# A change to a kernel

A Trainium2 kernel in Tile. Each change is traced through the code before it is run; then its result is given, and at the end why.

## The reference

~~~python
import math
import jax, jax.numpy as jnp
from jax import lax
import numpy as np
D_MODEL = 1024
BATCH = 1
SEQ = 512
DEPTH = 1
N_META = 16
BLOCK_Q = 128
RMS_EPS = 1e-6
MLA_HEADS = 16
MLA_Q_RANK = 256
MLA_KV_RANK = 128
MLA_NOPE_DIM = 64
MLA_ROPE_DIM = 32
MLA_V_DIM = 64
MLA_WIDTH = MLA_HEADS * MLA_V_DIM
MLA_SCALE = 1.0 / math.sqrt(MLA_NOPE_DIM + MLA_ROPE_DIM)
ROPE_THETA = 10000.0
FOX_HEADS = 16
FOX_HEAD_DIM = 64
FOX_WIDTH = FOX_HEADS * FOX_HEAD_DIM
FOX_SCALE = 1.0 / math.sqrt(FOX_HEAD_DIM)
IN_SPLITS = (MLA_Q_RANK, MLA_KV_RANK, MLA_ROPE_DIM, MLA_WIDTH,
             FOX_WIDTH, FOX_WIDTH, FOX_WIDTH, FOX_HEADS, FOX_WIDTH,
             D_MODEL, D_MODEL)
IN_WIDTH = sum(IN_SPLITS)
kernel_name = 'hybrid_mla_fox_gated_merge'
def rmsnorm(x, g):
    xf = x.astype(jnp.float32)
    y = xf * lax.rsqrt(jnp.mean(xf * xf, axis=-1, keepdims=True) + RMS_EPS)
    return (y * g.astype(jnp.float32)).astype(x.dtype)
def rope(x, pos):
    half = x.shape[-1] // 2
    inv_freq = ROPE_THETA ** (-jnp.arange(half, dtype=jnp.float32) / half)
    ang = pos.astype(jnp.float32)[:, None] * inv_freq[None, :]
    cos, sin = jnp.cos(ang), jnp.sin(ang)
    x1 = x[..., :half].astype(jnp.float32)
    x2 = x[..., half:].astype(jnp.float32)
    return jnp.concatenate([x1 * cos - x2 * sin, x1 * sin + x2 * cos], axis=-1).astype(x.dtype)
def causal_block_attention(q, k, v, scale, cum=None):
    B, H, L, _ = q.shape
    n_real = L - N_META
    nb = n_real // BLOCK_Q
    key_pos = jnp.arange(L)
    def attend(qb, qpos, cq=None):
        s = jnp.einsum('bhqd,bhkd->bhqk', qb, k, preferred_element_type=jnp.float32) * scale
        if cq is not None:
            s = s + (cq[..., :, None] - cum[:, :, None, :])
        s = jnp.where(key_pos[None, :] <= qpos[:, None], s, -jnp.inf)
        p = jax.nn.softmax(s, axis=-1)
        return jnp.einsum('bhqk,bhkd->bhqd', p.astype(v.dtype), v)
    out_meta = attend(q[:, :, :N_META], key_pos[:N_META],
                      None if cum is None else cum[:, :, :N_META])
    def to_blocks(a):
        a = a[:, :, N_META:]
        a = a.reshape((B, H, nb, BLOCK_Q) + a.shape[3:])
        return jnp.moveaxis(a, 2, 0)
    xs = (to_blocks(q), key_pos[N_META:].reshape(nb, BLOCK_Q))
    if cum is not None:
        xs = xs + (to_blocks(cum),)
    out_real = lax.map(lambda args: attend(*args), xs)
    out_real = jnp.moveaxis(out_real, 0, 2).reshape(B, H, n_real, v.shape[-1])
    return jnp.concatenate([out_meta, out_real], axis=2)
def setup_inputs(seed: int = 0) -> dict:
    key = jax.random.key(seed)
    ks = jax.random.split(key, 13)
    f32 = jnp.float32
    def gain(k, n):
        return 1.0 + 0.1 * jax.random.normal(k, (DEPTH, n), f32)
    def dense(k, fan_in, fan_out):
        return jax.random.normal(k, (DEPTH, fan_in, fan_out), f32) * fan_in ** -0.5
    return {
        'x': jax.random.normal(ks[0], (BATCH, SEQ, D_MODEL), f32),
        'meta_tokens': jax.random.normal(ks[1], (N_META, D_MODEL), f32),
        'pre_norm_g': gain(ks[2], D_MODEL),
        'w_in': dense(ks[3], D_MODEL, IN_WIDTH),
        'fox_forget_b': jax.random.uniform(ks[4], (DEPTH, FOX_HEADS), f32, 1.0, 4.0),
        'mla_q_norm_g': gain(ks[5], MLA_Q_RANK),
        'mla_kv_norm_g': gain(ks[6], MLA_KV_RANK),
        'w_uq': dense(ks[7], MLA_Q_RANK, MLA_HEADS * (MLA_NOPE_DIM + MLA_ROPE_DIM)),
        'w_ukv': dense(ks[8], MLA_KV_RANK, MLA_HEADS * (MLA_NOPE_DIM + MLA_V_DIM)),
        'w_br_mla': dense(ks[9], MLA_WIDTH, D_MODEL),
        'w_br_fox': dense(ks[10], FOX_WIDTH, D_MODEL),
        'w_out': dense(ks[11], D_MODEL, D_MODEL),
        'post_norm_g': gain(ks[12], D_MODEL),
    }
def reference(x, meta_tokens, pre_norm_g, w_in, fox_forget_b, mla_q_norm_g, mla_kv_norm_g,
              w_uq, w_ukv, w_br_mla, w_br_fox, w_out, post_norm_g):
    B, S, D = x.shape
    L = S + N_META
    pos = jnp.arange(L)
    h = jnp.concatenate([jnp.broadcast_to(meta_tokens[None].astype(x.dtype), (B, N_META, D)), x], axis=1)
    split_idx = np.cumsum(IN_SPLITS)[:-1].tolist()
    def fox_heads(t):
        return t.reshape(B, L, FOX_HEADS, FOX_HEAD_DIM).transpose(0, 2, 1, 3)
    for l in range(DEPTH):
        u = rmsnorm(h, pre_norm_g[l])
        proj = u @ w_in[l]
        (cq, ckv, k_pe_raw, z_mla, fq, fk, fv, f_logit, z_fox, gate_a, gate_b) = jnp.split(proj, split_idx, axis=-1)
        q = (rmsnorm(cq, mla_q_norm_g[l]) @ w_uq[l]).reshape(B, L, MLA_HEADS, MLA_NOPE_DIM + MLA_ROPE_DIM).transpose(0, 2, 1, 3)
        kv = (rmsnorm(ckv, mla_kv_norm_g[l]) @ w_ukv[l]).reshape(B, L, MLA_HEADS, MLA_NOPE_DIM + MLA_V_DIM).transpose(0, 2, 1, 3)
        q_nope, q_pe = q[..., :MLA_NOPE_DIM], q[..., MLA_NOPE_DIM:]
        k_nope, v_mla = kv[..., :MLA_NOPE_DIM], kv[..., MLA_NOPE_DIM:]
        k_pe = rope(k_pe_raw, pos)[:, None]
        q_m = jnp.concatenate([q_nope, rope(q_pe, pos)], axis=-1)
        k_m = jnp.concatenate([k_nope, jnp.broadcast_to(k_pe, (B, MLA_HEADS, L, MLA_ROPE_DIM))], axis=-1)
        o_mla = causal_block_attention(q_m, k_m, v_mla, MLA_SCALE)
        o_mla = o_mla.transpose(0, 2, 1, 3).reshape(B, L, MLA_WIDTH)
        y_mla = (o_mla * jax.nn.silu(z_mla)) @ w_br_mla[l]
        log_f = jax.nn.log_sigmoid((f_logit + fox_forget_b[l]).astype(jnp.float32)).transpose(0, 2, 1)
        cum = jnp.cumsum(log_f, axis=-1)
        o_fox = causal_block_attention(fox_heads(fq), fox_heads(fk), fox_heads(fv), FOX_SCALE, cum)
        o_fox = o_fox.transpose(0, 2, 1, 3).reshape(B, L, FOX_WIDTH)
        y_fox = (o_fox * jax.nn.silu(z_fox)) @ w_br_fox[l]
        mixed = (jax.nn.sigmoid(gate_a) * y_mla + jax.nn.sigmoid(gate_b) * y_fox) @ w_out[l]
        h = h + rmsnorm(mixed, post_norm_g[l])
    return h[:, N_META:]
_drawn_inputs = setup_inputs
def setup_inputs(seed=0):
    import zlib
    import numpy as np
    out = dict(_drawn_inputs(seed))
    spreads = {}
    factors = {}
    for name, (base, spread) in spreads.items():
        noise = np.random.default_rng([zlib.crc32(name.encode()), seed]).standard_normal(out[name].shape)
        drawn = base * np.exp(spread * noise) if base else spread * noise
        out[name] = __import__('jax').numpy.asarray(drawn.astype(out[name].dtype))
    for name, factor in factors.items():
        out[name] = (out[name] * factor).astype(out[name].dtype)
    return out
~~~

## The kernel

This version passes the check below. Parts that the changes do not touch are left out, as marked.

~~~python
import math
from contextlib import ExitStack, nullcontext
import numpy as np
import concourse.bass as bass
import concourse.tile as tile
from concourse import mybir
from concourse.masks import make_identity
from concourse._compat import with_exitstack
F32 = mybir.dt.float32
F32R = mybir.dt.float32r
F16 = mybir.dt.float16
BF16 = mybir.dt.bfloat16
I32 = mybir.dt.int32
AF = mybir.ActivationFunctionType
ALU = mybir.AluOpType
AX = mybir.AxisListType
PSUM = bass.MemoryType.PSUM
DRAM = bass.MemoryType.DRAM
D = 1024
S = 512
META = 16
L = S + META
NH = 16
KD = D // 128
EPS = 1e-6
R_Q = 256
R_KV = 128
NOPE = 64
ROPE = 32
HD = 64
THETA = 10000.0
# ... lines 32 to 38 stand in the diff
SF_STEP = 272
PN_STEP = 5
# ... lines 41 to 46 stand in the diff
def block_kernel(ctx: ExitStack, tc: tile.TileContext, x, meta_tokens, pre_norm_g, w_in, fox_forget_b,
                 mla_q_norm_g, mla_kv_norm_g, w_uq, w_ukv, w_br_mla, w_br_fox, w_out, post_norm_g,
                 rope_tok, rope_pe, out):
# ... lines 50 to 52 left out
    win = w_in[0].rearrange("(k p) f -> p k f", p=128)
# ... lines 54 to 57 left out
    const = ctx.enter_context(tc.tile_pool(name="const", bufs=1))
    dram = ctx.enter_context(tc.tile_pool(name="dram", bufs=1, space=DRAM))
    ident = const.tile([128, 128], F32, tag="ident", name="ident")
    make_identity(nc, ident)
# ... lines 62 to 69 stand in the diff
    qpe_dram = dram.tile([NH, 2, 2, 16, S], F32, tag="qpedram", name="qpe_dram")
    wp = ctx.enter_context(tc.tile_pool(name="wp", bufs=3))
    UP = 16
    uid = [0]
    written, sums_out = [False], []
    behind, lead, exps, held, first, halved, lowered = [], [], [], [], [], {}, {}
    def dma(out, src, start=None):
        with tc.issue_after(sums_out[0]) if written[0] and sums_out else nullcontext():
            ins = (start or nc.sync.dma_start)(out=out, in_=src)
        if written[0]:
            tc.keep_in_program_order(ins)
        return ins.ins
    def mm(*a, **k):
        nc.tensor.matmul(*a, **k)
    def tps(*a):
# ... lines 85 to 94 stand in the diff
            dims = src.shape[1:]
            w = int(np.prod(dims))
            names = "abcd"[: len(dims)]
            pat = f"p ({' '.join(names)}) -> p {' '.join(names)}"
            rv = raw[:, n : n + w].rearrange(pat, **{c: d for c, d in zip(names, dims)})
            dma(rv, src)
            parts.append((n, w))
            n += w
        return u, raw, parts, n
    low = [nc.gpsimd]
    def room_of(u, up=0):
        w = wp.tile([128, 2112], F32R, tag="w", name=f"w{u}")
        return [w[:, o + up : o + up + 1024] for o in (0, 1024)]
    def wsplit(ld, up=0):
        u, raw, parts, n = ld
        wh, wl = room_of(u, up)
        with tc.issue_after(behind[0]) if behind else nullcontext(), tc.high_priority(offset=first[0]) if first else nullcontext():
# ... lines 112 to 117 left out
    def weights(srcs, wrap, up=0):
        st = {}
        def load():
            if "l" not in st:
                st["l"] = wload(srcs())
        def get():
            load()
# ... lines 125 to 130 stand in the diff
    def passes(ps, wh, wl, ah, al, nk, sl):
        n = 0
        for k in range(nk):
            for w, a in ((wh, ah), (wh, al), (wl, ah)):
                mm(ps, w(k), a(k)[:, sl], start=(n == 0), stop=(n == 3 * nk - 1))
                n += 1
    thp = ctx.enter_context(tc.tile_pool(name="thp", bufs=5, side="right"))
    cctx = ExitStack()
    cqk = cctx.enter_context(tc.tile_pool(name="cqk", bufs=1))
    cTh, cTl = (cqk.tile([128, 3, ROW + L - META], F32R, tag=n, name=n)[:, :, ROW - META :] for n in ("cTh", "cTl"))
    accp = ctx.enter_context(tc.tile_pool(name="accp", bufs=3, space=PSUM))
    def acc(name):
        return accp.tile([128, 512], F32, tag="acc", name=name)
    ths = {}
# ... lines 145 to 150 stand in the diff
            return True
        for i, sl in enumerate(sls):
            n = sl.stop - sl.start
            for k in range(nk):
                def fn(i=i, sl=sl, k=k, n=n):
                    if "b" not in st:
# ... lines 157 to 162 stand in the diff
                    (wh, wl), (ah, al) = st["w"], act(k)
                    for q, (w, a) in enumerate(((wh, ah), (wh, al), (wl, ah))):
                        mm(ps, w(k), a[:, sl], start=(k == 0 and q == 0), stop=(k == nk - 1 and q == 2))
                    if k == nk - 1:
                        done(i, ps)
                out.append((3 * n / 2.4, fn))
# ... lines 169 to 186 stand in the diff
    fctx = ExitStack()
    hlp = fctx.enter_context(tc.tile_pool(name="hlp", bufs=2))
    fx = fctx.enter_context(tc.tile_pool(name="fx", bufs=1))
# ... lines 190 to 196 stand in the diff
            hl = hls[key]
# ... lines 198 to 211 stand in the diff
        pa1 = ph.enter_context(tc.tile_pool(name="pa1", bufs=1))
        pal = lctx.enter_context(tc.tile_pool(name="pal", bufs=1, side="right"))
        ppt = ph.enter_context(tc.tile_pool(name="ppt", bufs=2, space=PSUM))
        pps = ph.enter_context(tc.tile_pool(name="pps", bufs=2, space=PSUM, side="right"))
# ... lines 216 to 230 left out
        g8 = pa1.tile([KD, 128], F32, tag="g8", name="g8")
        nc.sync.dma_start(g8, pre_norm_g[0].rearrange("(k p) -> k p", p=128))
        gcol = pa1.tile([128, KD], F32, tag="gcol", name="gcol")
# ... lines 234 to 250 left out
        gq = pa1.tile([128, R_Q + R_KV], F32, tag="gq", name="gq")
        nc.sync.dma_start(gq[:, 0:R_Q], mla_q_norm_g[0:1].broadcast_to([128, R_Q]))
        nc.sync.dma_start(gq[:, R_Q:], mla_kv_norm_g[0:1].broadcast_to([128, R_KV]))
        rt = pa1.tile([128, 5, 4, 16], F32, tag="rt", name="rt")
        nc.sync.dma_start(rt, rope_tok)
        fb = pa1.tile([NH, 1], F32, tag="fb", name="fb")
# ... lines 257 to 266 stand in the diff
            ht = hts[t]
            hn = hns[t] = pa.tile([128, D], F32, tag="hn", name=f"hn{t}", bufs=3)
            st1 = sts[t] = pa.tile([128, 16], F32, tag="st1", name=f"st1_{t}")
            if t == 0:
                for i, sl in enumerate(halves):
# ... lines 272 to 284 left out
        def turn(t, which=range(2)):
            rows = 128 if t < 4 else META
            for half in which:
                pt = acc(f"pt{t}_{half}").rearrange("p (a b) -> p a b", a=4) if t in (1, 4) else \
                    ppt.tile([128, 4, 128], F32, tag="pt", name=f"pt{t}_{half}")
                pts0[t, half] = pt
                for kk in range(4):
                    k = 4 * half + kk
                    tps(pt[:, kk, :rows], hns[t][:rows, 128 * k : 128 * k + 128], ident[:rows, :rows])
        def turned(t, lo, ks, pin):
# ... lines 295 to 303 stand in the diff
        def turned_all(t):
            rows, d0 = (128, META + 128 * t) if t < 4 else (META, 0)
            for half in range(2):
                um = pa.tile([128, 4, 16], F32, tag="um", name=f"um{t}_{half}")
                ks, ts = slice(4 * half, 4 * half + 4), slice(d0, d0 + rows)
                nc.vector.tensor_tensor(out=um, in0=pts0[t, half][:, :, :rows], op=ALU.mult,
# ... lines 310 to 315 stand in the diff
            if t not in psms:
                psms[t] = acc("psm4") if t == 4 else pps.tile([128, 512], F32, tag="psm", name=f"psm{t}")
            rows = 128 if t < 4 else META
            ts = slice(d0, d0 + rows)
            for k in ks:
# ... lines 321 to 324 left out
        def back(t):
            rows, d0, q0 = (128, META + 128 * t, 0) if t < 4 else (META, 0, R_Q)
            psm = psms[t]
            sm = pa.tile([128, NSM], F32, tag="sm", name=f"sm{t}")
            st2 = pa.tile([128, 16], F32, tag="st2", name=f"st2_{t}")
# ... lines 330 to 336 stand in the diff
                for cs in range(2):
                    nc.vector.tensor_tensor(out=tm[i][:rows, cs], in0=psm[:rows, k0 + 16 * i : k0 + 16 * i + 16],
                                            in1=rt[:rows, t, 2 * i + cs], op=ALU.mult)
# ... lines 340 to 346 stand in the diff
            return sm
        def latent(t, sm):
            rows, d0, q0 = (128, META + 128 * t, 0) if t < 4 else (META, 0, R_Q)
            k0 = R_Q + R_KV
            pc = pps.tile([128, 4, 128], F32, tag="pc", name=f"pc{t}", bufs=1)
# ... lines 352 to 364 left out
        pin = tc.keep_in_program_order
        free = lambda ins: ins
        spun = acc("spun")
        for _ in range(10):
            mm(spun, KP[1][:, 0:128], KP[1][:, 0:512], start=True, stop=True)
        gps = ppt.tile([128, 4, 128], F32, tag="pt", name="gps")
# ... lines 371 to 377 stand in the diff
        squares(1, pin)
        scaled(1, pin)
        for c in range(3):
            pin(small_hi(c, nc.gpsimd.tensor_copy))
        turned(0, 0, range(KD), pin)
# ... lines 383 to 388 left out
        pin(small_hi(3, nc.scalar.copy))
        small(0, (1,), range(2))
        small(0, (0, 1), range(2, 6))
        small(1, (0, 1), range(6))
        small(0, (0, 1), range(6, KD))
# ... lines 394 to 399 stand in the diff
        scaled(4, pin)
        squares(3, pin)
        scaled(3, pin)
        small(0, (2,))
        sms = {0: back(0)}
        turn(2)
        turn(4)
# ... lines 407 to 435 stand in the diff
        nc.scalar.activation(fa[:, 0], fa[:, 0], AF.Exp, scale=-1.0)
        nc.scalar.activation(fa[:, 0], fa[:, 0], AF.Ln, bias=1.0)
        nc.gpsimd.tensor_scalar(out=fa[:, 1], in0=fT, scalar1=-1.0 / SC_FOX, scalar2=0.0, op0=ALU.mult, op1=ALU.max)
        nc.vector.scalar_tensor_tensor(out=fa[:, 1], in0=fa[:, 0], scalar=1.0 / SC_FOX, in1=fa[:, 1], op0=ALU.mult, op1=ALU.add)
        run(qk[7:])
        with tc.issue_after(lowered[("k", 1, 0), 1]):
            nc.vector.tensor_tensor_scan(out=fa[:, 0], data0=fa[:, 1], data1=fa[:, 2], initial=0.0, op0=ALU.add,
                                         op1=ALU.add)
# ... lines 444 to 466 stand in the diff
            return lambda name: stp.tile([128, 512], F32, tag=tag, name=name)
        def ov_bank(name):
            return ovp.tile([128, 512], F32, tag="ov", name=name)
        def two(tag):
            return lambda name: bank(tag + name[-1])(name)
        keybank[0] = lambda name: bank("b0")(name) if name[-1] == "0" else acc(name)
        cb = [[thp.tile([128, L], F32, tag="th", name=f"cb{n}{h}") for h in range(2)] for n in "pm"]
# ... lines 474 to 479 left out
        ptt = ac.tile([128, 18, 512], F16, tag="pt", name="pt")
# ... lines 481 to 486 left out
        gT = []
# ... lines 488 to 493 left out
            def load():
                if not ld:
                    ld.append(wload([wuq[:, :, 192 * pr : 192 * pr + 192], wukv[:, 256 * pr : 256 * pr + 256]]))
# ... lines 497 to 517 left out
            def room():
                if g == 0:
                    return [ptt[:, 8 * n : 8 * n + 8].rearrange("p a b -> p (a b)").bitcast(F32).rearrange("p (c s) -> p c s", c=4)
                            for n in range(2)]
                return gT[0][:, 4:8], gT[1][:, 4:8]
# ... lines 523 to 565 left out
        def k_mla(pr):
            return unit(f"mk{pr}", lambda: by_k(mw[pr][2], 1), ckv_act, 1, ALLT, hl_done(("k", 0, pr), L, HALF), two("b"))
        vsc = {}
        def v_unit(br, pr):
            st = {}
            if br == 0:
# ... lines 572 to 578 stand in the diff
                    st["ps"] = ps
                sc = st["sc"]
                nc.vector.tensor_reduce(out=sc[:, i : i + 1], in_=ps, op=ALU.max, axis=AX.X, apply_absolute_value=True)
                if i == 0:
                    return
                nc.vector.tensor_scalar(out=sc[:, 2:3], in0=sc[:, 0:1], scalar1=sc[:, 1:2], scalar2=None, op0=ALU.max)
                nc.vector.tensor_single_scalar(out=sc[:, 2:3].bitcast(I32), in_=sc[:, 2:3].bitcast(I32),
                                               scalar=0x7F800000, op=ALU.bitwise_and)
# ... lines 587 to 593 stand in the diff
                parts = [(vh[:, 0, 64 : 64 + META], lead, vh[:, 0, 0:META])]
                for q, p in enumerate((st["ps"][:, META:], ps)):
                    p = p.rearrange("p (j c) -> p j c", c=128)
                    hi, lo = (vh[:, 4 * q + 1 : 4 * q + 5].rearrange("p (j l) c -> p j l c", l=2)[:, :, l] for l in range(2))
                    nc.scalar.activation(hi, p, AF.Copy, scale=sc[:, 3:4])
# ... lines 599 to 620 stand in the diff
            nm_ = f"{br}{pr}"
            q, k = hls["q", br, pr], hls["k", br, pr]
            def sets(h, b, c0, w):
                hs = slice(64 * h, 64 * h + 64)
                qs, ks = slice(128 * b, 128 * b + 128), slice(c0, c0 + w)
# ... lines 626 to 734 left out
            def values():
                po = ov_bank(f"ov{nm_}")
                ph = [po[64 * h : 64 * h + 64] for h in range(2)]
                for h in range(2):
                    mm(ph[h], vps[br][0:80, 0, 64 * h : 64 * h + 64], pts[h][0:80, 0], start=True, stop=False)
                for j in range(4):
                    for i, (v, p) in enumerate(((0, 0), (0, 1), (1, 0))):
# ... lines 742 to 748 stand in the diff
            written[0] = True
            for x in range(2):
                store0(x, a, b)
# ... lines 752 to 768 left out
        def feed(br, pr):
            q = (q_mla, q_fox)[br](pr)
            k = (k_mla, k_fox)[br](pr)
            v, vts[br, pr] = v_unit(br, pr)
# ... lines 773 to 780 stand in the diff
        g = gate_unit()
        opening = pe0 + v + [(0, in_order)] + g[:4]
        begun = g[4:]
        fills = []
        for si, (br, pr) in enumerate(stages):
# ... lines 786 to 791 left out
            elif not last:
                fill = vts[br, pr] + q + k[:KD] + v + k[KD:]
            else:
                g = gate_unit()
                fill = vts[br, pr] + g + gate_unit() + gate_unit()
            if si == 5:
                pe, rest1, _ = pe_unit(1)
# ... lines 799 to 805 stand in the diff
        for r in (64, 32, 96):
            nc.sync.dma_start(f32(KP[0][r : r + ROPE]), f32(KP[0][0:ROPE]))
# ... lines 808 to 815 stand in the diff
        behind.clear()
        late = []
        for si, (br, pr) in enumerate(stages):
            last = si + 1 == len(stages)
            sc, n0, n1, va = attention(br, pr)
            fill = fills[si]
# ... lines 822 to 838 left out
            else:
# ... lines 840 to 844 left out
                run(fill[3:5])
                if si == 1:
                    behind[:] = exps[:1]
                if si == 2:
                    behind.clear()
# ... lines 850 to 860 stand in the diff
                        fill[17][1].prep()
                if br:
                    behind[:] = [halved[("k", 1, pr), 1]]
                run(fill[11:12])
# ... lines 865 to 873 left out
                run(fill[12:])
            written[0] = False
            if si == 1:
                behind[:] = [halved[("k", 1, 1), 0]]
            late = [va]
# ... lines 879 to 884 stand in the diff
    with ExitStack() as mg:
        mg.enter_context(tc.manual_schedule(engines={mybir.EngineType.PE}))
        m1 = mg.enter_context(tc.tile_pool(name="m1", bufs=1, side="right"))
        mgg = ExitStack()
        m2 = mgg.enter_context(tc.tile_pool(name="m2", bufs=1))
        HK = KD // 2
        gh, gl = (m2.tile([128, KD, S], F32R, tag=n, name=n) for n in ("gh", "gl"))
        thx[0] = mgg.enter_context(tc.tile_pool(name="thx", bufs=2))
        sp = mgg.enter_context(tc.tile_pool(name="sp", bufs=5, space=PSUM))
        tb = [m1.tile([128, HK, 512], F32, tag=f"tb{n}", name=f"tb{n}") for n in range(4)]
# ... lines 895 to 902 stand in the diff
                split_lo(nc.vector, gl[:, k], gT[br][:, k], gh[:, k])
        def py(i, br):
            def get():
                return by_k(wunit([wbr[br][:, :, 128 * i : 128 * i + 128]])[0], KD)
            def done(_, ps):
# ... lines 908 to 929 left out
        lo_, up = slice(0, 256), slice(256, 512)
# ... lines 931 to 939 left out
        def pair_py(i, br):
# ... lines 941 to 944 left out
            X, Y, Z = (sp.tile([128, 512], F32, tag="s", name=f"{n}{i}{br}")[:, 0:256] for n in "xyz")
# ... lines 946 to 973 left out
            t2 = take(b11)
            prod(X, A11, w11, True, False)
            nc.scalar.copy(c11, X)
# ... lines 977 to 982 stand in the diff
            nc.scalar.copy(c12, X)
            w22 = take(b22)
# ... lines 985 to 994 left out
            closed[i] = gated(c21, th1, up, X, False).ins
        closed = {}
        pairs = [pair_py(i, 1) for i in range(HK)]
        with tc.issue_after(normed[0]):
            split_to(A11, g11)
# ... lines 1000 to 1023 stand in the diff
                    for half in range(2):
                        k0 = HK * q + 2 * half
                        nc.sync.dma_start(tb[n][:, 2 * half : 2 * half + 2], wout[:, k0 : k0 + 2, 512 * c : 512 * c + 512])
            with tc.issue_after(closed[i]):
                for n in ((), (0,), (1,), (2, 3))[i]:
                    for half in range(2):
# ... lines 1030 to 1038 stand in the diff
                    ssum(slice({4: 0, 5: 2, 7: 3}[n], {4: 2, 5: 3, 7: 4}[n]))
        nc.scalar.activation(eps_t[0:1, 0:1], ths[PAIRED[-1], 0][0:1, 0:1], AF.Square)
        nc.scalar.activation(eps_t[0:1, 0:1], eps_t[0:1, 0:1], AF.Sqrt)
# ... lines 1042 to 1047 left out
        jk = op5.tile([128, 512], F32, tag="po", name="jk")
# ... lines 1049 to 1065 left out
        pin = tc.keep_in_program_order
        def block(ps, a, t0, w, c, r, first, last, cs=slice(0, 512)):
# ... lines 1068 to 1080 left out
        def squares_of(src, t, n, w=512):
# ... lines 1082 to 1085 left out
        def scaled_g(t, sl, src=None):
# ... lines 1087 to 1094 left out
        X, Z = ([op5.tile([128, 512], F32, tag="po", name=f"{n}{r}") for r in range(2)] for n in "xz")
        Y = [acc(f"y{r}") for r in range(2)]
# ... lines 1097 to 1143 left out
    half = ROPE // 2
    inv = np.float32(THETA) ** (-np.arange(half, dtype=np.float32) / np.float32(half))
# ... lines 1146 to 1173 left out
~~~

## The check

Each version is built for the chip and then run in the instruction-level simulator with its race detector on. The run must end, and the outputs must be finite and agree with the reference within bounds. A version can fail by a data race, a semaphore race, a deadlock, NaN or inf, wrong values, a read of memory that it has not written, or a refusal by the build. The simulator fills memory that was never written with NaN and refuses most reads of bytes that still belong to an earlier tile. Tile gives a tile its slot at its first write; tiles of one tag take their slots in the order in which the code first writes them, while other ready work may be reordered; a deadlock over slots is found when the kernel is built.

## Change 1, to the kernel above

~~~diff
--- before.py
+++ after.py
@@ -32,7 +32,7 @@
 O_CQ, O_ZM, O_FQ, O_FK, O_FV, O_F, O_ZF, O_GA, O_GB = 0, 416, 1440, 2464, 3488, 4512, 4528, 5552, 6576
 NSM = R_Q + R_KV + ROPE + NH
 SC_MLA = 1.0 / math.sqrt(NOPE + ROPE)
-SC_FOX = 1.0 / math.sqrt(HD)
+SC_FOX = 4.0 / math.sqrt(HD)
 NEG = -1.0e30
 PSCALE = 512.0
 GRP = ((0, 1, 2), (3,))
@@ -41,6 +41,7 @@
 HALF = 272
 CUT = 240
 ROW = 64
+ROW16 = 32
 def f32(ap):
     return ap.bitcast(F32)
 @with_exitstack
@@ -62,8 +63,11 @@
     eps_t = const.tile([128, 32], F32, tag="eps", name="eps_t")
     nc.gpsimd.memset(eps_t[:, 0:1], EPS)
     nc.gpsimd.memset(eps_t[:, 1:2], 4.0 * EPS)
-    uT0 = [const.tile([128, KD, ROW + L - META], F32R, tag=n, name=n) for n in ("uTh", "uTl")]
-    uTh, uTl = (t[:, :, ROW - META :] for t in uT0)
+    uTh, uTl = [const.tile([128, KD, L], F32R, tag=f"token{n}", name=n) for n in ("uTh", "uTl")]
+    hTh, hTl = (const.tile([128, KD, ROW16 + L - META], F16, tag=f"token{n}", name=n)[:, :, ROW16 - META :] for n in ("hTh", "hTl"))
+    spread = const.tile([128, 128], BF16, tag="spread", name="spread")
+    nc.gpsimd.memset(spread, 2.0 ** -14)
+    su = const.tile([128, 16], F32, tag="su", name="su")
     padp = ctx.enter_context(tc.tile_pool(name="padp", bufs=1, side="right"))
     pad = padp.tile([128, 40], F32, tag="pad", name="pad")
     c_dram = dram.tile([NH, L], F32, tag="cdram", name="c_dram")
@@ -85,10 +89,17 @@
         nc.tensor.transpose(*a)
     def split_lo(eng, lo, src, hi):
         return eng.tensor_tensor(out=lo, in0=src, in1=f32(hi), op=ALU.subtract)
-    def wload(srcs):
+    loads, more = [0], [None]
+    def wload(srcs, room=None):
         uid[0] += 1
         u = uid[0]
-        raw = wp.tile([128, 1024], F32, tag="wraw", name=f"wraw{u}")
+        loads[0] += 1
+        if room is not None:
+            raw = room()
+        elif more[0] is not None and loads[0] % 5 > 2:
+            raw = more[0].tile([128, 1024], F32, tag="wraw2", name=f"wraw{u}")
+        else:
+            raw = wp.tile([128, 1024], F32, tag="wraw", name=f"wraw{u}")
         n = 0
         parts = []
         for src in srcs:
@@ -125,6 +136,63 @@
             return wrap(wsplit(st["l"], up))
         get.load = load
         return get
+    scp = ctx.enter_context(tc.tile_pool(name="scp", bufs=6))
+    scale_bank = [None]
+    def scales(ws):
+        st = {}
+        def peak(j):
+            raw = ws[j].load()[1]
+            if "sc" not in st:
+                st["sc"] = scp.tile([128, 16], F32, tag="sc", name=f"sc{ws[0].src and uid[0]}")
+            mp = st["sc"][:, 0:1].bitcast(BF16)[:, j : j + 1]
+            nc.vector.tensor_reduce(out=mp, in_=raw, op=ALU.max, axis=AX.X, apply_absolute_value=True)
+        def run_():
+            if "done" in st:
+                return
+            st["done"] = True
+            for w in ws:
+                w.peak()
+            sc, n = st["sc"], len(ws)
+            ps = scale_bank[0](f"scale{uid[0]}")[:, 0:n]
+            mm(ps, spread, sc[:, 0:1].bitcast(BF16)[:, 0:n], start=True, stop=True)
+            t, inv, r = (sc[:, o : o + n] for o in (2, 4, 6))
+            nc.vector.tensor_scalar(out=t.bitcast(I32), in0=ps.bitcast(I32), scalar1=0x7F800000, scalar2=0x00800000,
+                                    op0=ALU.bitwise_and, op1=ALU.bitwise_or)
+            nc.vector.reciprocal(inv, t)
+            nc.gpsimd.tensor_scalar(out=r, in0=t, scalar1=su[:, 5:6], scalar2=1.0, op0=ALU.mult, op1=ALU.mult)
+            for j, w in enumerate(ws):
+                w.s, w.r = inv[:, j : j + 1], r[:, j : j + 1]
+        for j, w in enumerate(ws):
+            w.scale, w.at = run_, j
+            w.lift = lambda j=j: peak(j)
+    class Halved:
+        def __init__(self, src, room=None):
+            self.src, self.room, self.ld, self.seen, self.scale = src, room, None, False, None
+        def load(self):
+            if self.ld is None:
+                self.ld = wload([self.src()], self.room)
+            return self.ld
+        def peak(self):
+            if not self.seen:
+                self.seen = True
+                self.lift()
+        def __call__(self):
+            if self.scale is None:
+                scales([self])
+            self.scale()
+            u, raw, parts, n = self.ld
+            room = wp.tile([128, 2112], F32R, tag="w", name=f"w{u}")
+            hi, lo = (room.bitcast(F16)[:, o : o + 1024] for o in (0, 1024))
+            with tc.issue_after(behind[0]) if behind else nullcontext(), tc.high_priority(offset=first[0]) if first else nullcontext():
+                nc.scalar.activation(hi, raw, AF.Copy, scale=self.s)
+            with tc.issue_after(held[0]) if held else nullcontext():
+                if low[0] is nc.vector:
+                    nc.vector.scalar_tensor_tensor(out=lo, in0=raw, scalar=self.s, in1=hi, op0=ALU.mult, op1=ALU.subtract)
+                else:
+                    whole_ = f32(room[:, 1024:2048])
+                    nc.gpsimd.tensor_scalar(out=whole_, in0=raw, scalar1=self.s, scalar2=1.0, op0=ALU.mult, op1=ALU.mult)
+                    nc.gpsimd.tensor_tensor(out=lo, in0=whole_, in1=hi, op=ALU.subtract)
+            return by_k((hi, lo), KD)
     def by_k(part, nk):
         h, l = (t.rearrange("p (k f) -> p k f", k=nk) for t in part)
         return (lambda k: h[:, k, :]), (lambda k: l[:, k, :])
@@ -145,6 +213,7 @@
     def unit(name, getw, act, nk, sls, done, banks=None):
         st = {}
         out = []
+        middle = min(4, nk - 1)
         def prep():
             if "w" not in st:
                 st["w"] = getw()
@@ -157,6 +226,9 @@
                         st["b"] = prep()
                         for load in getattr(out[0][1], "nxt", ()):
                             load()
+                    if k == middle and not i:
+                        for job in getattr(out[0][1], "jobs", ()):
+                            job()
                     if k == 0:
                         st["ps"] = (banks or acc)(f"{name}{i}")
                     ps = st["ps"][:, :n]
@@ -169,18 +241,20 @@
         out[0][1].prep = prep
         if hasattr(getw, "load"):
             out[0][1].load = getw.load
+        if isinstance(getw, Halved):
+            out[0][1].halved = getw
         return out
     keybank = [None]
     REAL = [slice(META, L)]
     ALLT = [slice(0, HALF), slice(HALF, L)]
     def u_act(k):
-        return uTh[:, k, :], uTl[:, k, :]
+        return hTh[:, k, :], hTl[:, k, :]
     def cq_act(k):
         return cTh[:, k, :], cTl[:, k, :]
     def ckv_act(k):
         return cTh[:, 2, :], cTl[:, 2, :]
-    def win_w(off, i, up=0):
-        return weights(lambda: [win[:, :, off + 128 * i : off + 128 * i + 128]], lambda w: by_k(w[0], KD), up)
+    def win_w(off, i, room=None):
+        return Halved(lambda: win[:, :, off + 128 * i : off + 128 * i + 128], room)
     def run(steps):
         for _, fn in steps:
             fn()
@@ -190,7 +264,7 @@
     KP = [fx.tile([128, L], F32R, tag=n, name=n) for n in ("KPH", "KPL")]
     nc.vector.memset(f32(KP[1]), 0.0)
     hls = {}
-    def hl_done(key, n, w):
+    def hl_done(key, n, w, getw=None):
         def done(i, ps):
             if i == 0:
                 hls[key] = hlp.tile([128, 2, n], F32R, tag=f"hl{key[0]}", name="hl" + "".join(map(str, key)))
@@ -198,14 +272,18 @@
             o = w * i
             w_ = min(w, n - o)
             with tc.high_priority(offset=30), tc.issue_after(normed[0]) if key == ("q", 0, 0) else nullcontext():
-                halved[key, i] = nc.scalar.copy(hl[:, 0, o : o + w_], ps).ins
+                hi, lo = hl[:, 0, o : o + w_], hl[:, 1, o : o + w_]
+                halved[key, i] = (nc.scalar.activation(hi, ps, AF.Copy, scale=getw.r) if getw else nc.scalar.copy(hi, ps)).ins
             with tc.high_priority(offset=30):
-                lowered[key, i] = split_lo(nc.vector, hl[:, 1, o : o + w_], ps, hl[:, 0, o : o + w_]).ins
+                lowered[key, i] = (nc.vector.scalar_tensor_tensor(out=lo, in0=ps, scalar=getw.r, in1=f32(hi), op0=ALU.mult,
+                                                                  op1=ALU.subtract) if getw else split_lo(nc.vector, lo, ps, hi)).ins
         return done
     def q_fox(pr):
-        return unit(f"fq{pr}", win_w(O_FQ, pr), u_act, KD, REAL, hl_done(("q", 1, pr), S, S))
+        w = win_w(O_FQ, pr)
+        return unit(f"fq{pr}", w, u_act, KD, REAL, hl_done(("q", 1, pr), S, S, w))
     def k_fox(pr):
-        return unit(f"fk{pr}", win_w(O_FK, pr, UP), u_act, KD, ALLT, hl_done(("k", 1, pr), L, HALF), keybank[0])
+        w = win_w(O_FK, pr)
+        return unit(f"fk{pr}", w, u_act, KD, ALLT, hl_done(("k", 1, pr), L, HALF, w), keybank[0])
     lctx = ExitStack()
     with ExitStack() as ph:
         pa = ph.enter_context(tc.tile_pool(name="pa", bufs=2))
@@ -257,10 +335,11 @@
         nc.sync.dma_start(fb, fox_forget_b.rearrange("a h -> h a"))
         fa = pal.tile([NH, 3, L], F32, tag="fa", name="fa")
         nc.gpsimd.memset(fa[:, 2], 0.0)
-        fT = pal.tile([NH, L], F32, tag="fT", name="fT")
+        fT = thp.tile([128, L], F32, tag="th", name="fT")[0:NH]
         def rstd(dst, ss, n, epsc, rows, pin=lambda ins: ins):
             pin(nc.scalar.activation(dst, ss, AF.Sqrt, bias=eps_t[:rows, epsc : epsc + 1], scale=1.0 / n))
             pin(nc.vector.reciprocal(dst, dst))
+        nc.vector.tensor_reduce(out=su[0:KD, 8:9].bitcast(BF16)[:, 0:1], in_=g8, op=ALU.max, axis=AX.X, apply_absolute_value=True)
         hns, sts, pts0, squared = {}, {}, {}, {}
         def squares(t, pin):
             rows = 128 if t < 4 else META
@@ -295,9 +374,9 @@
             rows, d0 = (128, META + 128 * t) if t < 4 else (META, 0)
             for k in ks:
                 src = pts0[t, k // 4][:, k % 4, :rows]
-                hi, gk = uTh[:, k, d0 : d0 + rows], gcol[:, k : k + 1]
+                hi, gk = (uTh if t < 2 else hTh)[:, k, d0 : d0 + rows], gcol[:, k : k + 1]
                 if lo:
-                    pin(nc.vector.scalar_tensor_tensor(out=uTl[:, k, d0 : d0 + rows], in0=src, scalar=gk, in1=f32(hi),
+                    pin(nc.vector.scalar_tensor_tensor(out=uTl[:, k, d0 : d0 + rows], in0=src, scalar=gk, in1=f32(hi) if t < 2 else hi,
                                                        op0=ALU.mult, op1=ALU.subtract))
                 else:
                     pin(nc.scalar.activation(hi, src, AF.Copy, scale=gk))
@@ -310,6 +389,20 @@
                                         in1=gcol[:, ks].unsqueeze(2).broadcast_to([128, 4, rows]))
                 nc.scalar.copy(uTh[:, ks, ts], um)
                 split_lo(nc.vector, uTl[:, ks, ts], um, uTh[:, ks, ts])
+                nc.gpsimd.tensor_copy(hTh[:, ks, ts], um)
+                nc.gpsimd.tensor_tensor(out=hTl[:, ks, ts], in0=um, in1=hTh[:, ks, ts], op=ALU.subtract)
+        def widened(t, half, lo):
+            ks, ts = slice(4 * half, 4 * half + 4), slice(META + 128 * t, META + 128 * t + 128)
+            if lo:
+                nc.gpsimd.tensor_copy(hTl[:, ks, ts], f32(uTl[:, ks, ts]))
+            else:
+                nc.gpsimd.tensor_copy(uTh[:, ks, ts], hTh[:, ks, ts])
+        def narrowed(t):
+            ts = slice(META + 128 * t, META + 128 * t + 128)
+            rest = pa.tile([128, D], F32, tag="hn", name=f"rest{t}", bufs=3).rearrange("p (k s) -> p k s", k=KD)
+            nc.gpsimd.tensor_copy(hTh[:, :, ts], f32(uTh[:, :, ts]))
+            nc.gpsimd.tensor_tensor(out=rest, in0=f32(uTh[:, :, ts]), in1=hTh[:, :, ts], op=ALU.subtract)
+            nc.gpsimd.tensor_tensor(out=hTl[:, :, ts], in0=rest, in1=f32(uTl[:, :, ts]), op=ALU.add)
         psms = {}
         def small(t, which, ks=range(KD)):
             d0, q0 = (META + 128 * t, 0) if t < 4 else (0, R_Q)
@@ -330,7 +423,7 @@
             k0 = R_Q + R_KV
             both = [(a, b, i) for a, b, i in ((0, R_Q, 0), (R_Q, k0, 1)) if a >= q0]
             for a, b, i in both:
-                squared[t] = nc.scalar.activation(sm[:rows, a:b], psm[:rows, a:b], AF.Square, scale=(b - a) ** -0.5,
+                squared[t] = nc.scalar.activation(sm[:rows, a:b], psm[:rows, a:b], AF.Square, scale=su[:rows, 3 + i : 4 + i],
                                                   accum_out=st2[:rows, i : i + 1]).ins
             tm = [pa.tile([128, 2, 16], F32, tag="tm", name=f"tm{t}"), psm[:, NSM : NSM + 32].rearrange("p (c f) -> p c f", c=2)]
             for i in range(2):
@@ -340,7 +433,7 @@
             nc.vector.tensor_tensor(out=sm[:rows, k0 : k0 + 32].rearrange("p (a b) -> p a b", a=2), in0=tm[0][:rows],
                                     in1=tm[1][:rows], op=ALU.add)
             rstd(st2[:rows, 2 + both[0][2] : 4], st2[:rows, both[0][2] : 2], 1, 0, rows)
-            nc.scalar.copy(sm[:rows, k0 + 32 :], psm[:rows, k0 + 32 : NSM])
+            nc.scalar.activation(sm[:rows, k0 + 32 :], psm[:rows, k0 + 32 : NSM], AF.Copy, scale=su[:rows, 1:2])
             for a, b, i in both:
                 nc.vector.scalar_tensor_tensor(out=sm[:rows, a:b], in0=psm[:rows, a:b], scalar=st2[:rows, 2 + i : 3 + i],
                                                in1=gq[:rows, a:b], op0=ALU.mult, op1=ALU.mult)
@@ -371,7 +464,14 @@
         tps(gps[:, 0, 0:KD], g8, ident[0:KD, 0:KD])
         squares(0, pin)
         scaled(0, pin)
-        pin(nc.vector.tensor_copy(gcol, gps[:, 0, 0:KD]))
+        mm(gps[:, 1, 0:1], spread[0:KD], su[0:KD, 8:9].bitcast(BF16)[:, 0:1], start=True, stop=True)
+        pin(nc.vector.tensor_single_scalar(out=su[:, 0:1].bitcast(I32), in_=gps[:, 1, 0:1].bitcast(I32), scalar=0x7F800000,
+                                           op=ALU.bitwise_and))
+        pin(nc.vector.tensor_scalar(out=su[:, 1:2], in0=su[:, 0:1], scalar1=2.0 ** -100, scalar2=32.0, op0=ALU.max, op1=ALU.mult))
+        pin(nc.vector.reciprocal(su[:, 2:3], su[:, 1:2]))
+        pin(nc.vector.tensor_scalar(out=gcol, in0=gps[:, 0, 0:KD], scalar1=su[:, 2:3], scalar2=None, op0=ALU.mult))
+        for c, f in ((3, R_Q ** -0.5), (4, R_KV ** -0.5), (5, 0.5)):
+            nc.gpsimd.tensor_scalar(out=su[:, c : c + 1], in0=su[:, 1:2], scalar1=f, scalar2=None, op0=ALU.mult)
         turn(0)
         for _ in range(4):
             mm(spun, KP[1][:, 0:128], KP[1][:, 0:512], start=True, stop=True)
@@ -394,6 +494,8 @@
         small(1, (0, 1), range(6, KD))
         for c in (1, 2, 3):
             pin(small_lo(c, nc.vector))
+        nc.gpsimd.tensor_scalar(out=rt, in0=rt, scalar1=su[:, 1:2], scalar2=1.0, op0=ALU.mult, op1=ALU.mult)
+        nc.gpsimd.tensor_scalar(out=gq, in0=gq, scalar1=su[:, 1:2], scalar2=1.0, op0=ALU.mult, op1=ALU.mult)
         squares(2, pin)
         scaled(2, pin)
         squares(4, pin)
@@ -407,29 +509,44 @@
         small(1, (2,))
         turned_all(4)
         turned(2, 0, range(KD), free)
+        for half in range(2):
+            widened(2, half, 0)
         turned(2, 1, range(KD), free)
         sms[1] = back(1)
+        narrowed(0)
+        narrowed(1)
         three, first_half, second_half = (0, 1, 2), range(KD // 2), range(KD // 2, KD)
         small(4, three)
         sms[4] = back(4)
         latent(0, sms[0])
         turn(3, (0,))
         turned(3, 0, first_half, free)
+        widened(3, 0, 0)
         turned(3, 1, first_half, free)
         small(2, three, first_half)
         turn(3, (1,))
         turned(3, 0, second_half, free)
+        widened(3, 1, 0)
         turned(3, 1, second_half, free)
+        qk = q_fox(0) + k_fox(0)
+        fq_, fk_ = (fn.halved for _, fn in qk if hasattr(fn, "halved"))
+        scales([fq_, fk_])
         latent(1, sms[1])
         small(2, three, second_half)
+        scale_bank[0] = lambda name: ppt.tile([128, 4, 128], F32, tag="pt", name=name)[:, 0]
+        fq_.scale()
+        for t in (2, 3):
+            for half in range(2):
+                widened(t, half, 1)
+        behind[:] = [squared[1]]
+        qk[0][1].prep()
         sms[2] = back(2)
         small(3, three, first_half)
         latent(4, sms[4])
         small(3, three, second_half)
         sms[3] = back(3)
         latent(2, sms[2])
-        qk = q_fox(0) + k_fox(0)
-        behind[:] = [squared[1]]
+        qk[8][1].prep()
         run(qk[:7])
         latent(3, sms[3])
         nc.scalar.activation(fa[:, 0], fT, AF.Abs)
@@ -444,23 +561,25 @@
         with tc.issue_after(halved[("k", 1, 0), 1]):
             nc.scalar.activation(pad[0:1, 0:1], eps_t[0:1, 0:1], AF.Exp)
         nc.sync.dma_start(c_dram, fa[:, 0])
-    gctx = ctx.enter_context(ExitStack())
+    scale_bank[0] = acc
     PAIRED = [i + 4 * j for i in range(4) for j in range(2)]
     gates = [(i, br) for br in (1, 0) for i in PAIRED]
     thx = [None]
-    def gate_unit():
+    def gate_unit(room=None):
         i, br = gates.pop(0)
+        w = win_w((O_GA, O_GB)[br], i, room)
         def done(_, ps):
             if len(ths) % 7 > 4:
                 ths[i, br] = thx[0].tile([128, S], F32, tag="thx", name=f"th{i}{br}")
             else:
                 ths[i, br] = thp.tile([128, L], F32, tag="th", name=f"th{i}{br}")[:, 0:S]
-            nc.scalar.activation(ths[i, br], ps, AF.Tanh, scale=0.5)
-        return unit(f"pg{i}{br}", win_w((O_GA, O_GB)[br], i), u_act, KD, REAL, done)
+            nc.scalar.activation(ths[i, br], ps, AF.Tanh, scale=w.r)
+        return unit(f"pg{i}{br}", w, u_act, KD, REAL, done)
     with ExitStack() as att:
         att.enter_context(tc.manual_schedule(engines={mybir.EngineType.PE}))
         ac = att.enter_context(tc.tile_pool(name="ac", bufs=1))
         aw = att.enter_context(tc.tile_pool(name="aw", bufs=2))
+        more[0] = att.enter_context(tc.tile_pool(name="wx", bufs=2))
         stp = att.enter_context(tc.tile_pool(name="stp", bufs=1, space=PSUM))
         ovp = att.enter_context(tc.tile_pool(name="ovp", bufs=1, space=PSUM))
         def bank(tag):
@@ -572,7 +691,7 @@
                 get = lambda: by_k(mw[pr][3], 1)
                 nk, act = 1, ckv_act
             else:
-                get, nk, act = win_w(O_FV, pr, UP), KD, u_act
+                get, nk, act = win_w(O_FV, pr), KD, u_act
             def done(i, ps):
                 if i == 0:
                     st["sc"] = aw.tile([128, 16], F32, tag="vsc", name=f"vsc{br}{pr}", bufs=4)
@@ -587,7 +706,11 @@
                 nc.vector.tensor_scalar(out=sc[:, 2:3], in0=sc[:, 2:3], scalar1=2.0 ** -100, scalar2=2.0 ** -14,
                                         op0=ALU.max, op1=ALU.mult)
                 nc.vector.reciprocal(sc[:, 3:4], sc[:, 2:3])
-                nc.gpsimd.tensor_scalar(out=sc[:, 4:5], in0=sc[:, 2:3], scalar1=0.5 / PSCALE, scalar2=None, op0=ALU.mult)
+                if br:
+                    nc.gpsimd.tensor_scalar(out=sc[:, 4:5], in0=sc[:, 2:3], scalar1=get.r, scalar2=2.0 / PSCALE, op0=ALU.mult,
+                                            op1=ALU.mult)
+                else:
+                    nc.gpsimd.tensor_scalar(out=sc[:, 4:5], in0=sc[:, 2:3], scalar1=1.0 / PSCALE, scalar2=None, op0=ALU.mult)
                 lead = st["ps"][:, 0:META]
                 nc.scalar.activation(vh[:, 0, 0:64].rearrange("p (r c) -> p r c", c=32)[:, :, 0:META],
                                      lead.unsqueeze(1).broadcast_to([128, 2, META]), AF.Copy, scale=sc[:, 3:4])
@@ -599,22 +722,25 @@
                     parts.append((lo, p, hi))
                 for lo, p, hi in parts:
                     nc.vector.scalar_tensor_tensor(out=lo, in0=p, scalar=sc[:, 3:4], in1=hi, op0=ALU.mult, op1=ALU.subtract)
-                vsc[br, pr] = sc[:, 4:5]
+                vsc[br, pr] = sc
             def tr():
                 dma(vps[br], vh.rearrange("p t c -> p (t c)"), nc.sync.dma_start_transpose)
             return unit(f"v{br}{pr}", get, act, nk, ALLT, done, two("c")), [(0, tr)]
         sils = {}
         def z_unit(br, pr):
+            w = win_w((O_ZM, O_ZF)[br], pr)
             def done(i, pz):
                 sil = aw.tile([128, S], F32, tag="sil", name=f"sil{br}{pr}")
                 with tc.high_priority(offset=60), nullcontext() if pr or not br else tc.issue_after(normed[0]):
-                    ins = nc.scalar.activation(sil, pz, AF.Tanh, scale=0.5)
+                    ins = nc.scalar.activation(sil, pz, AF.Tanh, scale=w.r)
                     nc.vector.scalar_tensor_tensor(out=sil, in0=sil, scalar=1.0, in1=pz, op0=ALU.add, op1=ALU.mult)
                 if written[0] and not br:
                     behind.append(ins.ins)
                 sils[br, pr] = sil
+                sc = vsc[br, pr]
+                nc.gpsimd.tensor_scalar(out=sc[:, 5:6], in0=w.r, scalar1=sc[:, 4:5], scalar2=1.0, op0=ALU.mult, op1=ALU.mult)
             room = ov_bank if br and not pr else None
-            return unit(f"z{br}{pr}", win_w((O_ZM, O_ZF)[br], pr), u_act, KD, REAL, done, room)
+            return unit(f"z{br}{pr}", w, u_act, KD, REAL, done, room)
         def attention(br, pr):
             scale = (SC_MLA, SC_FOX)[br]
             three_first = (br, pr) == stages[0]
@@ -742,7 +868,7 @@
                         for h in range(2):
                             mm(ph[h][:, 128 * j :], vps[br][:, 1 + 2 * j + v, 64 * h : 64 * h + 64], pts[h][:, 1 + 2 * j + p, 128 * j :], start=False,
                                stop=(j == 3 and i == 2))
-                nc.vector.scalar_tensor_tensor(out=gT[br][:, pr, :], in0=po, scalar=vsc[br, pr], in1=sils[br, pr],
+                nc.vector.scalar_tensor_tensor(out=gT[br][:, pr, :], in0=po, scalar=vsc[br, pr][:, 5:6], in1=sils[br, pr],
                                                op0=ALU.mult, op1=ALU.mult)
             return scores, norm(0), norm(1), values
         def stores(a, b):
@@ -773,8 +899,12 @@
             return q, k, v
         def ahead(steps):
             fns = [fn for _, fn in steps if hasattr(fn, "load")]
+            ws = [fn.halved for fn in fns if hasattr(fn, "halved")]
+            for n in range(0, len(ws), 2):
+                scales(ws[n : n + 2])
             for n, fn in enumerate(fns):
-                fn.nxt = [f.load for f in fns[n + 1 : n + 4]]
+                fn.nxt = [f.halved.peak if hasattr(f, "halved") else f.load for f in fns[n + 1 : n + 5]]
+                fn.jobs = [f.halved.scale for f in fns[n + 1 : n + 3] if hasattr(f, "halved")] + [f.prep for f in fns[n + 1 : n + 3]]
         v, vts[1, 0] = v_unit(1, 0)
         pe0, rest0, store0 = pe_unit(0)
         pe_rest = [(0, lambda x=x: rest0(x)) for x in range(2)]
@@ -799,7 +929,8 @@
                 fill[17:17] = pe
             fills.append(fill)
         tail = gate_unit()
-        ahead(opening + sum(fills, []) + tail)
+        after = [gate_unit() for _ in range(2)]
+        ahead(opening + sum(fills, []) + tail + sum(after, []))
         run(pe0)
         sums_out[:] = bias(0)
         behind.clear()
@@ -808,8 +939,7 @@
         nc.sync.dma_start(f32(KP[1][64 : 64 + ROPE]), f32(KP[1][0:ROPE]))
         masked_bias()
         lctx.close()
-        gpool = gctx.enter_context(tc.tile_pool(name="gpool", bufs=1, side="right"))
-        gT += [gpool.tile([128, KD, S], F32, tag=n, name=n) for n in ("gT0", "gT1")]
+        gT += [const.tile([128, KD, S], F32, tag=f"tokenuT{n}", name=f"gT{i}") for i, n in enumerate("hl")]
         run(opening[len(pe0) : -4])
         behind[:] = [halved[("k", 1, 0), 1]]
         run(opening[-4:])
@@ -850,11 +980,11 @@
                 n0()
                 if pr and not (br or last):
                     bias(pr + 1)
-                run(fill[5:9])
                 if si == 1:
                     low[0] = nc.vector
                     fill[9][1].prep()
                     low[0] = nc.gpsimd
+                run(fill[5:9])
                 run(fill[9:11])
                 if si == 1:
                     with tc.high_priority(offset=60):
@@ -879,6 +1009,7 @@
         run(tail[:4])
         va()
         run(tail[4:])
+    more[0] = None
     fctx.close()
     cctx.close()
     low[0] = nc.vector
@@ -895,8 +1026,14 @@
         a1 = [m1.tile([128, HK, 256], F32R, tag=n, name=n) for n in ("a1h", "a1l")]
         a2 = [m1.tile([128, HK, S], F32R, tag=n, name=n) for n in ("a2h", "a2l")]
         mx = gT[0]
-        sh, sl = ([t.rearrange("p k s -> p (k s)")[:, 1024 * j : 1024 * j + 1024].rearrange("p (k s) -> p k s", k=HK)
-                   for j in range(4)] for t in uT0)
+        sh, sl = [], []
+        def spare_room(n, dt):
+            return m1.tile([128, 1024], dt, tag=f"room{n}", name=f"room{n}_{uid[0]}")
+        def sum_rooms():
+            for n in "hl":
+                t = const.tile([128, 2, 1024], F32R, tag=f"tokenhT{n}", name=f"sums{n}")
+                sh.extend(t[:, j].rearrange("p (k s) -> p k s", k=HK) for j in range(2))
+            sl.extend(spare_room(n, F32R).rearrange("p (k s) -> p k s", k=HK) for n in range(4))
         def halved_g(br):
             for k in range(KD):
                 nc.scalar.copy(gh[:, k], gT[br][:, k])
@@ -977,6 +1114,7 @@
             w21 = take(b21)
             prod(Z, S1, t1, True, False)
             nc.scalar.copy(c22, Z)
+            yield "half"
             t3 = take(b12)
             comb(b21, b21, b11)
             prod(X, S2, t2, False, False)
@@ -1000,24 +1138,34 @@
             split_to(A22, g22)
             comb(g22, g21, g22, ALU.add)
             split_to(S1, g22)
-        run(gate_unit())
+        run(after[0])
         next(pairs[0])
         with tc.issue_after(normed[0]):
             comb(g21, g11, g21)
             comb(g11, g22, g11)
             split_to(S2, g11)
         next(pairs[0])
-        run(gate_unit())
+        run(after[1])
         with tc.issue_after(normed[0]):
             split_to(A12, g12)
             comb(g12, g12, g11)
             split_to(S3, g21)
             split_to(S4, g12)
+        def bank_s(name):
+            return sp.tile([128, 512], F32, tag="s", name=name)
+        scale_bank[0] = bank_s
+        later = [gate_unit(lambda n=n: spare_room(n % 4, F32)) for n in range(len(gates))]
+        lws = [u[0][1].halved for u in later]
+        for n in range(0, len(lws), 2):
+            scales(lws[n : n + 2])
         for i in range(HK):
-            for _ in pairs[i]:
-                pass
+            for w in lws[2 * i : 2 * i + 2]:
+                w.peak()
+            for at in pairs[i]:
+                if at:
+                    lws[2 * i].scale()
             for half in range(2):
-                run(gate_unit())
+                run(later[2 * i + half])
                 held.clear()
             if i == 0:
                 for n, (q, c) in enumerate(((0, 0), (0, 1), (1, 1), (1, 0))):
@@ -1030,9 +1178,12 @@
                         tsum(n, half)
         halved_g(0)
         for n, i in enumerate(PAIRED):
+            if not n:
+                lws[-1].scale()
             py(i, 0)
-            if gates:
-                run(gate_unit())
+            if not n:
+                run(later[-1])
+                sum_rooms()
             elif n >= 4:
                 done = n // 2 if n < 7 else HK
                 if n in (4, 5, 7):
~~~

### Trace

1. The hunks in order.
- `SC_FOX` is four times larger. `ROW16=32` is new.
- `uTh/uTl` become const tiles [128,8,528] F32R, tags `tokenuTh/l`. `hTh/hTl` are F16, width 544, sliced from 16. `spread` (bf16) and `su` are new.
- `wload` gains `room` and the second tag `wraw2`.
- `scales` and `Halved` are new (tag `sc`, 6 slots).
- `unit` gains `jobs`. `u_act` returns `hTh/hTl`. `win_w` returns `Halved`.
- `hl_done` scales by `getw.r`. `fT` moves to tag `th`.
- `turned`, `turned_all`, `widened`, `narrowed` move data between the two copies of u.
- `back`, `gcol`, `rt`, `gq` take `su` factors.
- The gate, v, z and value scales change. `ahead` prepares two units in front. `after` is new.
- `gT` takes the `tokenuT*` slots; `gpool` goes.
- The merge phase gets `room0..3`, `sum_rooms` and `later`.

2. Scale of u. `spread` is 2^-14, and the matmul sums 8 row maxima of about 1.3, giving 10·2^-14. The mask `0x7F800000` keeps 2^-11. Then `su1 = 2^-6`, `su2 = 64`, and `gcol` is 64g. A normalised element near 4.5 reaches about 370, inside fp16. Undoing: `back` squares with `su[3+i] = su1·n^-0.5`; `gq`, `rt` and the logit copy each carry `su1` once. The meta rows go through the same `gcol`. No factor is left over.

3. Scale of the weights. The partition maxima are near 0.1, so the sum is about 12.8·2^-14, `t = 2^-11` and `inv = 2048`. Elements reach about 350 in fp16, and `lo` keeps the residual. `r = t·su5` with `su5 = su1/2`, so `ps·r` is half the true projection.
- q and k are both half, so scores are a quarter; `SC_FOX` is four times larger. The forget term divides by the same name, so it agrees.
- Gates: `Tanh(scale=w.r)` gives tanh(x/2), as before.
- v fox: `sc4 = sc2·r·2/PSCALE`, then `sc5 = sc4·w.r`; halves ½·2·½ leave the former 0.5. MLA: 1/PSCALE times half the z scale, also 0.5.
Is any wrong by a factor? No.

4. Legality of the small operations. `sc[:,0:1].bitcast(BF16)` holds two bf16 values; the groups have at most two members. Both operands of the spread matmul are bf16, and those of the projections are fp16. The gpsimd instructions added touch SBUF only: `um`, `hTh`, `su`, `sc`, `raw` among others. The PSUM reads of `ps` and `gps` are on VectorE. The Trainium skill's PSUM page bars GpSimd from PSUM; nothing added breaks that. A bf16 max output is selection with one rounding, no accumulation; only exponent bits are then used, so `t` and `r` stay consistent.
The `spread` matmul with `start=True` into `gps[:,1,0:1]` shares a bank with the g8 transpose; it clears bits, not data, so column block 0 stays readable.

5. Who writes u before each read?
- t=0,1: `turned` writes `uTh`, `uTl`; `narrowed(0/1)` forms hTh and hTl = (uTh−hTh)+uTl.
- t=2,3: `turned` writes `hTh` and the residual in `uTl`; `widened(..,0)` copies to `uTh` before `small(2..)` and `small(3..)`; `widened(..,1)` fills `hTl` for both halves of both tiles before `run(qk[:7])`.
- t=4: `turned_all` writes all four.
Slices: 32+512 wide from 16 gives 528 = L. Tokens 0..15 and 16..527 are covered.

6. Does `rest` in tag `hn` (3 slots) block? First writes are in the order 0,1,2,4,3,rest0,rest1. hn4 takes hn0's slot, hn3 hn1's, rest0 hn2's, rest1 hn4's. `turn(2)` and `turn(4)` come before `narrowed(0)`, so both releases precede. `turn(3)` reads a third slot that neither claims.

7. Inside one weight tile: `hi`, `lo` are fp16 columns 0..2047, bytes 0..4095; `whole_` is F32R columns 1024..2047, bytes 4096..8191. They are disjoint, and the tile has 8448 bytes.

8. Do the weight slots close a cycle? At U's first step `nxt` peaks U+1..U+4; U+1 is already prepared by U-1's job. At the middle, `jobs` scale and prepare U+1 and U+2. Raw tiles outstanding are about U+2..U+4, against 3+2 slots; five consecutive loads take five different slots. Tiles of tag `w`: U, U+1, U+2, three slots. U+3's first write waits for U's matmuls, which PE issues before U+1's middle where the two units are not interleaved.
An MLA weight tile that is still held would delay U+3, whose own matmuls come after; its splitting lines are left out. `f.prep` exists for each unit built by `unit`, which sets `prep` beside `load`.
The scale matmul stands in PE order at a middle step, after both peaks of its pair have been emitted; its bank is freed by one VectorE read. The `sc` tiles live for roughly three pairs; six slots suffice.

9. `wx` dies with `att`. Could `after` read a dead `wraw2`? Both are peaked before `tail`, and by its step `tail[4]` (middle 4) the scale and prep of both have run, so the splits are emitted inside the block. The weight tiles themselves are in `wp`.

10. `gT` reuses `tokenuTh/l`: 16384 bytes against 16896. All printed reads of `uTh/uTl` are in the first phase, so the release precedes. `sum_rooms` takes `tokenhTh/l`, 8192 against 8704, after `run(later[-1])`, the last reader of `hTh`.
`sh` is empty until then; is it used earlier? Before the change its storage was `uT0`, still read by the gate units until n=0, so a valid earlier write was not possible there.

11. Merge loop. Gates taken: 1 + 3 + 1 + 2 = 7, so `later` has 9 members; indices 0..7 in the loop, 8 at n=0. At i=0 `lws[0], lws[1]` use room0, room1; i=2 reuses them after their splits; index 8 takes room0 again. X, Y, Z plus one scale bank is 4 of `sp`'s 5. The yield `"half"` follows Z's drain `c22`; nothing waits backwards.

12. `z_unit`'s `done` reads `vsc[br, pr]`: the fox v is run in the opening or in an earlier fill, and the MLA v stands in the same fill before `zb[5:]`, so the name exists. `fT` as a fifth `th` tile beside the four `cb` tiles is freed before the gates take slots. Space: the first phase grows by roughly 13 KiB, later phases shrink by 32 KiB of `gpool` against about 15 to 31 KiB of additions; a total cannot be formed.

13. Weighing: no certain fault was met. The riskiest new access is `gT` and `sums` in the slots of u; the tag reuse after the last printed reader closes it, with `tail[4]`'s preparation closing `wx`. Residual doubts are space in the first phase and slots around MLA weights. The forecast is that the version holds.

Verdict before the run: it passes the check (chance of passing: 70 in 100).

### Result

The version passed the check.

## Why change 1 passed

A near version produced NaN or inf:

~~~text
NonfiniteError: the PE array's copy of I-633's weights has 16384 nonfinite elements, 100%
~~~

From that version to this one:

~~~diff
--- before.py
+++ after.py
@@ -69,5 +69,4 @@
     nc.gpsimd.memset(spread, 2.0 ** -14)
     su = const.tile([128, 16], F32, tag="su", name="su")
-    junk = const.tile([128, 512], BF16, tag="junk", name="junk")
     padp = ctx.enter_context(tc.tile_pool(name="padp", bufs=1, side="right"))
     pad = padp.tile([128, 40], F32, tag="pad", name="pad")
@@ -147,6 +146,5 @@
                 st["sc"] = scp.tile([128, 16], F32, tag="sc", name=f"sc{ws[0].src and uid[0]}")
             mp = st["sc"][:, 0:1].bitcast(BF16)[:, j : j + 1]
-            nc.vector.scalar_tensor_tensor(out=junk, in0=raw[:, 0:512], scalar=2.0 ** -100, in1=raw[:, 512:1024],
-                                           op0=ALU.mult, op1=ALU.mult, accum_out=mp)
+            nc.vector.tensor_reduce(out=mp, in_=raw, op=ALU.max, axis=AX.X, apply_absolute_value=True)
         def run_():
             if "done" in st:
@@ -159,5 +157,6 @@
             mm(ps, spread, sc[:, 0:1].bitcast(BF16)[:, 0:n], start=True, stop=True)
             t, inv, r = (sc[:, o : o + n] for o in (2, 4, 6))
-            nc.vector.tensor_single_scalar(out=t.bitcast(I32), in_=ps.bitcast(I32), scalar=0x7F800000, op=ALU.bitwise_and)
+            nc.vector.tensor_scalar(out=t.bitcast(I32), in0=ps.bitcast(I32), scalar1=0x7F800000, scalar2=0x00800000,
+                                    op0=ALU.bitwise_and, op1=ALU.bitwise_or)
             nc.vector.reciprocal(inv, t)
             nc.gpsimd.tensor_scalar(out=r, in0=t, scalar1=su[:, 5:6], scalar2=1.0, op0=ALU.mult, op1=ALU.mult)
~~~

The easiest place to break is the power-of-two scale that brings each weight block into fp16: `hi` is `raw` times `inv`, so `inv` must follow the size of `raw`. The line that keeps it right is `tensor_reduce(out=mp, in_=raw, op=ALU.max, axis=AX.X, apply_absolute_value=True)`. Maxima near 0.1 in 128 partitions, summed with 2^-14, give about 12.8·2^-14. The AND leaves 2^-11, the OR of 0x00800000 sets the lowest exponent bit and makes 2^-10, so `inv` is 1024 and elements stay in the low hundreds. `r` comes from the same `t`, so the factor cancels.

The near version fed `mp` from `accum_out` of signed products times 2^-100, which does not measure magnitude. If the accumulator adds, the scale sum is near 2^-116 and `inv` near 2^116; if the sum reaches zero, the reciprocal is infinite. With `inv` near 2^116 every nonzero weight overflows fp16. That fits the message: 16384 elements, 128 by 128, all nonfinite in a matmul's weights. Which of the two routes occurred, and which block I-633 loads, is not printed; but the two versions differ only in `junk`, `mp` and `t`, so the fault entered through the scale. The OR also keeps `t` nonzero for an all-zero block (not run). The rule comes from the code's arithmetic; the message agrees with it.

On a chip. No chip run of this version is shown, and a pass in the simulator leaves that open.

The trace in hindsight. The forecast was right. On the point where the near version breaks, step 3 decides: the scale derives from row maxima and the factors of `r` cancel.

Step 3 is false in "`t = 2^-11` and `inv = 2048`". It passes over `op1=ALU.bitwise_or` with 0x00800000: 2^-11 has exponent field 116, the OR makes it 117, so `t` is 2^-10 and `inv` 1024. "Elements reach about 350" falls with it; the largest weights of one block, near 0.14, reach about 143. The cancellation stands.

Step 8 rested on left-out MLA splitting lines, and step 12 formed no space total. By the printed shapes the first phase grows by about 12.6 KiB, and the additions are about 22.7 KiB in attention and 30.7 KiB in the merge, against the 32 KiB of `gpool`. The pass settles both doubts for build and simulator. The trace did not ask what happens when the measured peak is tiny or zero, which the near version exposes.

To carry over. When a change scales weights into fp16 by a measured power of two, check that the measurement follows the largest magnitude and cannot be zero before the reciprocal, and apply every bit operation, the OR included, to a real exponent.
